# A change to a kernel

A Trainium2 kernel in Tile. Each change is traced through the code before it is run; then its result is given, and at the end why.

## The inputs

From the reference program:

~~~python
D_MODEL = 1024
BATCH = 1
SEQ = 512
DEPTH = 1
ATT_HEADS = 16
ATT_KV_HEADS = 2
ATT_HEAD_DIM = 64
WINDOW = 128
ATT_BLOCK = 128
SSD_EXPAND = 2
SSD_D_INNER = SSD_EXPAND * D_MODEL
SSD_HEAD_DIM = 64
SSD_HEADS = SSD_D_INNER // SSD_HEAD_DIM
SSD_GROUPS = 4
SSD_STATE = 128
SSD_CONV = 4
SSD_CHUNK = 128
FFN_HIDDEN = -(-8 * D_MODEL // (3 * 256)) * 256
LN_EPS = 1e-5
RMS_EPS = 1e-5
DEEPNORM_ALPHA = (2 * DEPTH) ** 0.25
DEEPNORM_BETA = (8 * DEPTH) ** -0.25
Q_DIM = ATT_HEADS * ATT_HEAD_DIM
KV_DIM = ATT_KV_HEADS * ATT_HEAD_DIM
BC_DIM = SSD_GROUPS * SSD_STATE
CONV_DIM = SSD_D_INNER + 2 * BC_DIM
IN_SIZES = (Q_DIM, KV_DIM, KV_DIM, SSD_D_INNER, SSD_D_INNER, BC_DIM, BC_DIM, SSD_HEADS, 2 * D_MODEL)
IN_DIM = sum(IN_SIZES)
kernel_name = 'hybrid_ssd_swa_sink_alibi_deepnorm'
~~~

The reference program's inputs, by name, type and shape:

~~~text
x: float32 [1, 512, 1024]
ln_in_g: float32 [1024]
ln_in_b: float32 [1024]
w_in: float32 [1, 1024, 8480]
conv_w: float32 [1, 4, 3072]
conv_b: float32 [1, 3072]
dt_bias: float32 [1, 32]
a_log: float32 [1, 32]
d_skip: float32 [1, 32]
ssd_norm_w: float32 [1, 2048]
att_sinks: float32 [1, 16]
w_ssd_out: float32 [1, 2048, 1024]
w_att_out: float32 [1, 1024, 1024]
w_mix_out: float32 [1, 1024, 1024]
ln_mix_g: float32 [1, 1024]
ln_mix_b: float32 [1, 1024]
w_ffn_gate: float32 [1, 1024, 2816]
w_ffn_up: float32 [1, 1024, 2816]
w_ffn_down: float32 [1, 2816, 1024]
ln_ffn_g: float32 [1, 1024]
ln_ffn_b: float32 [1, 1024]
~~~

## The kernel

This version passes the check below.

~~~python
from contextlib import ExitStack
from functools import partial
import numpy as np
import concourse.bass as bass
import concourse.tile as tile
from concourse import mybir
from concourse.masks import make_identity
from concourse._compat import with_exitstack
F32 = mybir.dt.float32
F32R = mybir.dt.float32r
I32 = mybir.dt.int32
AF = mybir.ActivationFunctionType
ALU = mybir.AluOpType
AX = mybir.AxisListType
P = 128
S = 512
D = 1024
NT = S // P
KD = D // P
NQ = 8
NG = 4
NH = 32
NF = 22
EPS = 1e-5
ALPHA = 2.0 ** 0.25
BIG = 1e30
LAST = 7
RAW = 4
F_ATT = (2.0, 2.0, 0.5, 5.5, 1.0)
F_SSD = ((6.0, 6.0, 6.0), (6.0, 6.0, 6.0), (6.0, 6.0, 6.0), (5.0, 5.0, 5.0))
F_END = (12.0, 4.0, 8.0)
U_K, U_V, U_Q = 0, 1, 2
U_XBC = 10
U_Z = 34
U_GA = 50
U_GB = 58
U_YB = 66
U_YA = 74
U_MIX = 90
U_FG = 98
U_FU = 120
U_FD = 142
N_UNITS = 164
C_CW = 0
C_CB = 96
C_DS = 120
C_NW = 136
C_DTB = 152
C_LN = 153
N_COLS = 201
@with_exitstack
def kernel_body(
    ctx: ExitStack,
    tc: tile.TileContext,
    x: bass.AP,
    wall: bass.AP,
    wdt: bass.AP,
    pcol: bass.AP,
    a_log: bass.AP,
    sinks: bass.AP,
    ln_in: bass.AP,
    ln_mix: bass.AP,
    ln_ffn: bass.AP,
    out: bass.AP,
):
    nc = tc.nc
    ctx.enter_context(tc.manual_schedule(engines={mybir.EngineType.PE}))
    PSUM = bass.MemoryType.PSUM
    def pool(name, bufs=1, **kw):
        return tc.tile_pool(name=name, bufs=bufs, reuse_waits="tile", **kw)
    def gap(pl, size):
        pl.tile([P, size // 4], F32, name="gap", tag=f"gap{size}")
    const = ctx.enter_context(pool("const"))
    wp = ctx.enter_context(pool("wp"))
    dram = ctx.enter_context(tc.tile_pool(name="dram", bufs=1, space=bass.MemoryType.DRAM))
    ident = const.tile([P, P], F32, name="ident")
    make_identity(nc, ident)
    tri = const.tile([P, P], F32, name="tri")
    nc.gpsimd.memset(tri, 1.0)
    nc.gpsimd.affine_select(
        out=tri, in_=tri, pattern=[[1, P]], compare_op=ALU.is_ge, fill=0.0,
        base=0, channel_multiplier=-1,
    )
    ones = const.tile([P, P], F32, name="ones")
    nc.gpsimd.memset(ones, 1.0)
    ones_r = const.tile([P, P], F32R, name="ones_r")
    nc.scalar.copy(out=ones_r, in_=ones)
    eps_t = const.tile([P, 1], F32, name="eps_t")
    nc.gpsimd.memset(eps_t, EPS)
    pc = const.tile([P, N_COLS], F32, name="pc")
    class Units:
        def __init__(self, order, ahead, slots):
            self.order, self.ahead, self.slots = order, ahead, slots
            self.raws, self.split, self.nload, self.nsplit, self.pos = {}, {}, 0, 0, 0
        def load(self, upto):
            while self.nload < min(upto, len(self.order)):
                w = wp.tile([P, D], F32, name="w_raw", tag="w_raw", bufs=RAW)
                nc.sync.dma_start(out=w, in_=wall[self.order[self.nload]])
                self.raws[self.nload] = w
                self.nload += 1
        def prepare(self, upto, eng=None, copy=None):
            while self.nsplit < min(upto, len(self.order)):
                self.load(self.nsplit + RAW)
                w = self.raws.pop(self.nsplit)
                slot = self.slots(self.nsplit, self.order[self.nsplit])
                if len(slot) == 2:
                    hi, lo = slot
                else:
                    pl, tag, bufs = slot
                    hi = pl.tile([P, D], F32R, name="w_hi", tag=tag + "h", bufs=bufs)
                    lo = pl.tile([P, D], F32R, name="w_lo", tag=tag + "l", bufs=bufs)
                (copy or nc.scalar.copy)(out=hi, in_=w)
                self.last = (eng or nc.vector).tensor_sub(out=lo, in0=w, in1=hi.bitcast(F32))
                self.split[self.nsplit] = (hi, lo)
                self.nsplit += 1
        def next(self, unit, kt=KD, ahead=None):
            assert self.order[self.pos] == unit, (self.pos, self.order[self.pos], unit)
            self.prepare(self.pos + (self.ahead if ahead is None else ahead))
            self.pos += 1
            return tuple(a.rearrange("p (k n) -> p k n", k=kt) for a in self.split.pop(self.pos - 1))
    def mm3(ps, lhs, rhs, start, stop):
        (lh, ll), (rh, rl) = lhs, rhs
        nc.tensor.matmul(ps, lh, rh, start=start, stop=False)
        nc.tensor.matmul(ps, lh, rl, start=False, stop=False)
        nc.tensor.matmul(ps, ll, rh, start=False, stop=stop)
    class Filler:
        def __init__(self):
            self.q, self.done, self.owed = [], set(), 0.0
        def add(self, name, gen):
            self.q.append((name, gen))
        def step(self):
            while self.q:
                name, gen = self.q[0]
                try:
                    next(gen)
                    return True
                except StopIteration:
                    self.q.pop(0)
                    self.done.add(name)
            return False
        def fill(self, us):
            self.owed += us / 0.65
            while self.owed >= 1.0 and self.step():
                self.owed -= 1.0
            self.owed = min(self.owed, 1.0)
        def need(self, name):
            while name not in self.done:
                if not self.step():
                    assert name in self.done, name
                self.owed -= 1.0
    def ln_stats(pl, src, between=None, cuts=(0, 512, 1024)):
        n = len(cuts) - 1
        st = pl.tile([P, 4, 6], F32, name="ln_st", tag="ln_st", bufs=2)[:, 0:n]
        for i in range(n):
            nc.vector.bn_stats(out=st[:, i], in_=src[:, cuts[i]:cuts[i + 1]])
            if i == 0 and between:
                between()
        mv = pl.tile([P, 2], F32, name="ln_mv", tag="ln_mv", bufs=3)
        nc.vector.bn_aggr(out=mv, in_=st)
        rs = pl.tile([P, 1], F32, name="ln_rs", tag="ln_rs", bufs=3)
        nc.scalar.activation(rs, mv[:, 1:2], AF.Sqrt, bias=eps_t, scale=1.0)
        return mv[:, 0:1], rs
    def normalize(src, mean, rs):
        nc.vector.tensor_scalar(
            out=src, in0=src, scalar1=mean, scalar2=rs, op0=ALU.subtract, op1=ALU.mult)
    def affine(src, dst, gb):
        first = nc.gpsimd.tensor_mul(dst, src, gb[:, 0])
        nc.gpsimd.tensor_add(dst, dst, gb[:, 1])
        return first
    def load_gb(gb, ap, eng=nc.sync):
        eng.dma_start(out=gb, in_=ap.unsqueeze(0).broadcast_to([P, 2, D]))
    def transposed_k(pp, f, srcs, k, ln, hi, lo, lo_eng, on_act=False, between=None):
        n = len(srcs) * P
        ps = pp.tile([P, n], F32, name="ps_tr", tag="ax")
        for i, t in enumerate(srcs):
            nc.tensor.transpose(ps[:, i * P:(i + 1) * P], t[:, k * P:(k + 1) * P], ident)
            if between:
                between(i)
        g = pc[:, C_LN + 16 * ln + k:C_LN + 16 * ln + k + 1]
        b = pc[:, C_LN + 16 * ln + 8 + k:C_LN + 16 * ln + 8 + k + 1]
        nc.scalar.activation(hi, ps, AF.Identity, bias=b, scale=g)
        if on_act:
            nc.scalar.activation(f, ps, AF.Identity, bias=b, scale=g)
        else:
            nc.vector.tensor_scalar(out=f, in0=ps, scalar1=g, scalar2=b, op0=ALU.mult, op1=ALU.add)
        return lo_eng.tensor_sub(out=lo, in0=f, in1=hi.bitcast(F32))
    def split_to(hi, lo, src):
        nc.scalar.copy(out=hi, in_=src)
        return nc.vector.tensor_sub(out=lo, in0=src, in1=hi.bitcast(F32))
    h_d = dram.tile([S, D], F32, name="h_d")
    a_d = dram.tile([P, P], F32, name="a_d")
    e_d = dram.tile([P, P], F32, name="e_d")
    def xbc(g):
        return [U_XBC + 16 + g, U_XBC + 20 + g] + [U_XBC + 4 * g + t for t in range(4)]
    x0 = xbc(0)
    order = [U_K, U_V, U_Q, U_Q + 1, U_Q + 2]
    for t in range(3, NQ):
        order += [x0.pop(0), U_Q + t]
    order += x0
    order += [U_GB + f for f in range(KD)]
    order += [U_YB + f for f in range(KD)]
    for g in range(NG):
        if g + 1 < NG:
            order += xbc(g + 1)
        order += [U_Z + 4 * g + t for t in range(4)]
        if g > 0:
            order += [U_YA + 4 * (g - 1) + i for i in range(4)]
    order += [U_GA + f for f in range(KD)] + [U_YA + 12 + i for i in range(4)]
    units = Units(
        order, 3, lambda i, u: (kv_w[:, 2 * i], kv_w[:, 2 * i + 1]) if i < 2 else (wp, "w_", 3))
    p1 = ctx.enter_context(ExitStack())
    ph1 = p1.enter_context(pool("ph1"))
    psA = p1.enter_context(tc.tile_pool(name="psA", bufs=3, space=PSUM, reuse_waits="tile"))
    psX = p1.enter_context(tc.tile_pool(name="psX", bufs=5, space=PSUM, reuse_waits="tile"))
    hT_hi = ph1.tile([P, KD, S], F32R, name="hT_hi")
    hT_lo = ph1.tile([P, KD, S], F32R, name="hT_lo")
    filler = Filler()
    fill, need = filler.fill, filler.need
    def axt(shape, name):
        return psX.tile(shape, F32, name=name, tag="ax")
    def acc_tile(name):
        return psA.tile([P, S], F32, name=name, tag="mm")
    def product(unit, a_hi, a_lo, evac):
        ps = acc_tile("ps_mm")
        hi, lo = units.next(unit)
        for k in range(KD):
            mm3(ps, (hi[:, k], lo[:, k]), (a_hi[:, k], a_lo[:, k]), k == 0, k == KD - 1)
            if k == KD - 1:
                evac(ps)
            yield
    def cols(t):
        return t.rearrange("p (g j c t) -> p g j c t", g=NG, j=2, c=NT)
    dtv = const.tile([P, P], F32, name="dtv")
    dec = const.tile([P, P], F32, name="dec")
    cdec = const.tile([P, P], F32, name="cdec")
    nac = const.tile([P, P], F32, name="nac")
    gap(const, 32)
    def dt_chain(dtr, ps):
        nc.scalar.activation(dtr, ps[0:NH], AF.Identity, bias=pc[0:NH, C_DTB:C_DTB + 1], scale=1.0)
        nc.vector.tensor_add(dtr, dtr, ps[NH:2 * NH])
        yield
        w = ph1.tile([P, 9 * P], F32, name="dt_w", tag="tB")
        xd, ee, ss, s2, pl, dA, acT, eT, ea = (w[:, i * P:(i + 1) * P] for i in range(9))
        ea = ea[:, 0:NH]
        pst = axt([P, NT, NH], "ps_dtT")
        for c in range(NT):
            nc.tensor.transpose(pst[:, c], dtr[:, c * P:(c + 1) * P], ident[0:NH, 0:NH])
        xd5 = cols(xd)
        pst5 = pst.rearrange("p c (g t j) -> p g j c t", g=NG, t=4)
        for g in range(NG):
            nc.vector.tensor_copy(xd5[:, g], pst5[:, g])
        nc.vector.scalar_tensor_tensor(out=ee, in0=xd, scalar=-1.0, in1=xd, op0=ALU.mult, op1=ALU.min)
        first = nc.scalar.activation(ee, ee, AF.Exp)
        nc.vector.tensor_scalar_add(ss, ee, 2.0)
        nc.vector.reciprocal(ss, ss)
        nc.vector.tensor_mul(ss, ss, ee)
        nc.vector.tensor_mul(s2, ss, ss)
        nc.vector.tensor_scalar_mul(pl, s2, 1.0 / 17.0)
        for n in range(7, 0, -1):
            nc.vector.scalar_tensor_tensor(
                out=pl, in0=pl, scalar=1.0 / (2 * n + 1), in1=s2, op0=ALU.add, op1=ALU.mult)
        nc.vector.scalar_tensor_tensor(out=pl, in0=pl, scalar=1.0, in1=ss, op0=ALU.add, op1=ALU.mult)
        nc.vector.tensor_scalar_max(xd, xd, 0.0)
        nc.vector.scalar_tensor_tensor(out=dtv, in0=pl, scalar=2.0, in1=xd, op0=ALU.mult, op1=ALU.add)
        with tc.issue_after(first.ins):
            nc.scalar.activation(ea, al_b, AF.Exp)
        ea5 = ea.rearrange("p (g t j) -> p g j t", g=NG, t=4)
        dA5, dt5 = cols(dA), cols(dtv)
        for g in range(NG):
            for j in range(2):
                nc.vector.scalar_tensor_tensor(
                    out=dA5[:, g, j], in0=dt5[:, g, j], scalar=-1.0,
                    in1=ea5[:, g, j].unsqueeze(1).broadcast_to([P, NT, 4]), op0=ALU.mult, op1=ALU.mult)
        yield
        ps1 = axt([P, P], "ps_ac")
        nc.tensor.matmul(ps1, tri, dA, start=True, stop=True)
        ps2 = axt([P, P], "ps_tot")
        nc.tensor.matmul(ps2, ones, dA, start=True, stop=True)
        ps3 = axt([P, P], "ps_acT")
        nc.tensor.matmul(ps3, dA, tri, start=True, stop=True)
        nc.vector.tensor_scalar_mul(nac, ps1, -1.0)
        nc.scalar.activation(cdec, ps2, AF.Exp)
        nc.vector.tensor_add(dec, ps2, nac)
        nc.scalar.activation(dec, dec, AF.Exp)
        nc.vector.tensor_copy(acT, ps3)
        nc.scalar.activation(eT, ps3, AF.Exp)
        nc.gpsimd.dma_start(out=a_d, in_=acT)
        nc.gpsimd.dma_start(out=e_d, in_=eT)
        yield
    xbc_t = {}
    def g_xbc(g, i):
        if i < 2:
            unit_i = 16 + 4 * i + g
            dst = ph1.tile([P, S], F32, name="bc_f", tag="bc", bufs=4)
        else:
            unit_i = 4 * g + i - 2
            dst = ph1.tile([P, S], F32, name="xs_f", tag="xs", bufs=8)
        xbc_t[g, i] = dst
        def evac(ps):
            acc = ph1.tile([P, S], F32, name="cacc", tag="cacc", bufs=2) if g > 0 else dst
            cw = C_CW + 4 * unit_i
            nc.scalar.activation(
                acc, ps, AF.Identity, bias=pc[:, C_CB + unit_i:C_CB + unit_i + 1], scale=pc[:, cw + 3:cw + 4])
            for d in range(1, 4):
                nc.vector.scalar_tensor_tensor(
                    out=acc[:, d:], in0=ps[:, :S - d], scalar=pc[:, cw + 3 - d:cw + 4 - d],
                    in1=acc[:, d:], op0=ALU.mult, op1=ALU.add)
            if g > 0:
                nc.scalar.activation(dst, acc, AF.Silu)
        yield from product(U_XBC + unit_i, hT_hi, hT_lo, evac)
    at_stack = ExitStack()
    at = at_stack.enter_context(pool("att", side="right"))
    x_sb = at.tile([P, NT, D], F32, name="x_sb", tag="attT_lo")
    kv_w = at.tile([P, 4, D], F32R, name="kv_w", tag="attT_hi")
    wdt_sb = at.tile([P, KD, NH], F32, name="wdt_sb")
    wdt_r = at.tile([P, KD, P], F32R, name="wdt_r")
    wdt_hi, wdt_lo = wdt_r[:, :, 0:NH], wdt_r[:, :, NH:2 * NH]
    nc.gpsimd.memset(wdt_r[:, :, 2 * NH:].bitcast(F32), 0.0)
    kd = [at.tile([P, 2, S], F32R, name=f"kd{i}") for i in range(2)]
    v_sb = at.tile([P, NT, P], F32, name="v_sb")
    q_t = {}
    def evac_q(t, ps):
        q_t[t] = at.tile([P, 2, S], F32R, name="q_f", tag="q_f", bufs=2)
        for j in range(2):
            own, other = (slice(64 * h, 64 * h + 64) for h in (j, 1 - j))
            nc.scalar.mul(out=q_t[t][own, j], in_=ps[own], mul=0.125)
            nc.vector.scalar_tensor_tensor(
                out=q_t[t][other, j], in0=ps[own], scalar=0.125, in1=q_t[t][own, j].bitcast(F32),
                op0=ALU.mult, op1=ALU.subtract)
    def g_q(t):
        yield from product(U_Q + t, hT_hi, hT_lo, lambda ps: evac_q(t, ps))
    def g_gb(f):
        yield from product(
            U_GB + f, hT_hi, hT_lo, lambda ps: nc.scalar.copy(out=tB[:, f], in_=ps))
    def g_yb(f):
        yield from product(
            U_YB + f, attT_hi, attT_lo,
            lambda ps: nc.vector.tensor_tensor(out=tB[:, f], in0=tB[:, f], in1=ps, op=ALU.mult))
    def scores(t):
        kv, q = t // 4, q_t[t]
        bp = at.tile([P, 2, 2, P], F32, name="bp", tag="bp", bufs=2)
        with tc.issue_after(dve_ins.ins):
            for j in range(2):
                nc.vector.tensor_scalar_mul(bp[:, j], relm, -(2.0 ** (-0.5 * (2 * t + j + 1))))
        sc = at.tile([P, 2, NT, P], F32, name="sc", tag="sc", bufs=2)
        for j in range(2):
            for half in range(2):
                ps = axt([P, 2, 2, P], "ps_sc")
                for i in range(2):
                    n = 2 * half + i
                    ks = slice(max(n - 1, 0) * P, (n + 1) * P)
                    def keys(a):
                        return a.unsqueeze(1).broadcast_to([a.shape[0], 2, P]) if n == 0 else a
                    nc.tensor.matmul(
                        ps[:, i], q[:, j, n * P:(n + 1) * P], keys(kd[kv][:, 0, ks]), start=True, stop=False)
                    nc.tensor.matmul(
                        ps[:, i], q[:, j, n * P:(n + 1) * P], keys(kd[kv][:, 1, ks]), start=False, stop=True)
                nb = slice(1 - half, 2)
                nc.vector.copy_predicated(
                    out=ps[:, nb, 1], mask=beyond.unsqueeze(1).broadcast_to([P, 1 + half, P]), data=ps[:, nb, 0])
                nc.vector.tensor_tensor(
                    out=sc[:, j, 2 * half:2 * half + 2], in0=ps[:, :, 1],
                    in1=bp[:, j, 1].unsqueeze(1).broadcast_to([P, 2, P]) if half else bp[:, j], op=ALU.add)
            if j == 0:
                yield
        nm = at.tile([P, 2, NT], F32, name="nm", tag="nm", bufs=2)
        nc.vector.tensor_reduce(out=nm, in_=sc, op=ALU.max, axis=AX.X, negate=True)
        sk = slice(2 * t, 2 * t + 2)
        nc.vector.tensor_tensor(
            out=nm, in0=nm, in1=nsnk[:, sk].unsqueeze(2).broadcast_to([P, 2, NT]), op=ALU.min)
        es = at.tile([P, 2, NT], F32, name="es", tag="es", bufs=2)
        nc.vector.tensor_tensor(
            out=es, in0=nm, in1=snk[:, sk].unsqueeze(2).broadcast_to([P, 2, NT]), op=ALU.add)
        nc.scalar.activation(es, es, AF.Exp)
        sm = at.tile([P, 2, NT], F32, name="sm", tag="sm", bufs=2)
        for j in range(2):
            for n in range(NT):
                a = sc[:, j, n]
                last_exp[0] = nc.scalar.activation(
                    a, a, AF.Exp, bias=nm[:, j, n:n + 1], scale=1.0, accum_out=sm[:, j, n:n + 1])
        nc.vector.tensor_add(sm, sm, es)
        nc.vector.reciprocal(sm, sm)
        for j in range(2):
            nc.gpsimd.tensor_tensor(
                out=sc[:, j], in0=sc[:, j], in1=sm[:, j].unsqueeze(2).broadcast_to([P, NT, P]), op=ALU.mult)
        att_p[t] = sc
        yield
    att_p, last_exp = {}, [None]
    def weighted_values(t):
        kv, sc = t // 4, att_p.pop(t)
        pT = at.tile([P, 2, 7, P], F32, name="pT", tag="pT", bufs=1)
        for j in range(2):
            ps = axt([P, NT, P], "ps_pt")
            for n in range(NT):
                nc.tensor.transpose(ps[:, n], sc[:, j, n], ident)
            nc.scalar.copy(out=pT[:, j, 1::2], in_=ps[:, 1:])
            nc.gpsimd.affine_select(
                out=pT[:, j, 1::2], in_=pT[:, j, 1::2], pattern=[[0, NT - 1], [-1, P]], compare_op=ALU.is_ge,
                fill=0.0, base=-1, channel_multiplier=1)
            nc.vector.tensor_tensor(
                out=pT[:, j, 0::2], in0=ps, in1=tri.unsqueeze(1).broadcast_to([P, NT, P]), op=ALU.mult)
            yield
        ps = axt([P, S], "ps_o")
        for n in (0, 2, 1, 3):
            w = min(2, NT - n)
            for j in range(2):
                nc.tensor.matmul(
                    ps[64 * j:64 * j + 64, n * P:(n + w) * P], v_sb[:, n, kv * 64:kv * 64 + 64],
                    pT[:, j, 2 * n:2 * n + w].rearrange("p b k -> p (b k)"),
                    start=(n == 0), stop=(n == NT - 1))
        split_to(attT_hi[:, t], attT_lo[:, t], ps)
        yield
    x0 = [(0, i) for i in range(6)]
    filler.add("q1", g_q(1))
    filler.add("q2", g_q(2))
    for t in range(3, NQ):
        filler.add(("x",) + x0[0], g_xbc(*x0.pop(0)))
        filler.add(f"q{t}", g_q(t))
    filler.add("x0", g_xbc(*x0.pop(0)))
    for f in range(KD):
        filler.add("gb", g_gb(f))
    rel_i = at.tile([P, 2, P], I32, name="rel_i")
    relm = at.tile([P, 2, P], F32, name="relm")
    beyond = at.tile([P, P], I32, name="beyond")
    def keep(a, past, fill):
        sign = 1 if past else -1
        nc.gpsimd.affine_select(
            out=a, in_=a, pattern=[[sign, P]], compare_op=ALU.is_ge, fill=fill, base=-int(past),
            channel_multiplier=-sign)
    nc.gpsimd.iota(rel_i, pattern=[[P, 2], [-1, P]], base=0, channel_multiplier=1)
    nc.gpsimd.tensor_copy(relm, rel_i)
    keep(relm[:, 0], False, 0.0)
    keep(relm[:, 1], True, 0.0)
    nc.gpsimd.tensor_add(relm[:, 1], relm[:, 1], relm[:, 0])
    keep(relm[:, 0], False, BIG)
    nc.gpsimd.memset(beyond.bitcast(F32), 1.0)
    keep(beyond.bitcast(F32), True, 0.0)
    for ti in range(NT):
        for o in range(2 if ti == 0 else 1):
            os = slice(o * 512, (o + 1) * 512) if ti == 0 else slice(0, D)
            nc.sync.dma_start(out=x_sb[:, ti, os], in_=x[ti * P:(ti + 1) * P, os])
    nc.sync.dma_start(out=wdt_sb, in_=wdt)
    nc.sync.dma_start(out=pc, in_=pcol)
    units.load(3)
    w = []
    ps_warm = acc_tile("ps_warm")[:, 0:P]
    ps = [axt([P, S], "ps_dt"), axt([P, S], "ps_k"), acc_tile("ps_v"), acc_tile("ps_q")]
    f_t = at.tile([P, 3, S], F32, name="f_t", tag="pT")
    x_t = [x_sb[:, ti] for ti in range(NT)]
    def warm_up(n):
        for _ in range(n):
            nc.tensor.transpose(ps_warm, ident, ident)
    def hT_tile(k, **kw):
        return transposed_k(psX, f_t[:, k % 3], x_t, k, 0, hT_hi[:, k], hT_lo[:, k], nc.vector, **kw)
    with tc.manual_schedule(engines={mybir.EngineType.DVE, mybir.EngineType.Activation}):
        nc.scalar.activation(at.tile([P, 1], F32, name="root"), eps_t, AF.Sqrt)
        warm_up(40)
        nmr = at.tile([P, NT + 1], F32, name="nmr")
        def row_scale(ti, mean, rs):
            nc.vector.reciprocal(rs, rs)
            nc.vector.scalar_tensor_tensor(
                out=nmr[:, ti:ti + 1], in0=mean, scalar=-1.0, in1=rs, op0=ALU.mult, op1=ALU.mult)
            nc.scalar.activation(x_t[ti], x_t[ti], AF.Identity, bias=nmr[:, ti:ti + 1], scale=rs)
        def act_stats(src):
            junk = f_t.rearrange("p a b -> p (a b)")[:, 0:D]
            mv = at.tile([P, 2], F32, name="ln_mv", tag="ln_mv", bufs=3)
            nc.scalar.activation(junk, src, AF.Identity, scale=1.0 / D, accum_out=mv[:, 0:1])
            nm = nmr[:, NT:NT + 1]
            nc.scalar.mul(out=nm, in_=mv[:, 0:1], mul=-1.0)
            nc.scalar.activation(junk, src, AF.Square, bias=nm, accum_out=mv[:, 1:2])
            rs = at.tile([P, 1], F32, name="ln_rs", tag="ln_rs", bufs=3)
            nc.scalar.activation(rs, mv[:, 1:2], AF.Sqrt, bias=eps_t, scale=1.0 / D)
            return mv[:, 0:1], rs
        row_scale(0, *ln_stats(at, x_t[0]))
        st1 = act_stats(x_t[1])
        st2 = ln_stats(at, x_t[2])
        st3 = ln_stats(at, x_t[3], partial(row_scale, 1, *st1))
        nc.vector.reciprocal(st2[1], st2[1])
        normalize(x_t[2], *st2)
        nc.vector.reciprocal(st3[1], st3[1])
        for a in (slice(0, 256), slice(256, D)):
            normalize(x_t[3][:, a], *st3)
        units.prepare(1)
        hT_tile(0, between=lambda i: warm_up(8 * (i < 3)))
        nc.scalar.copy(out=wdt_hi, in_=wdt_sb)
        nc.vector.tensor_sub(out=wdt_lo, in0=wdt_sb, in1=wdt_hi.bitcast(F32))
        units.prepare(2)
        hT_tile(1)
        units.prepare(3)
        w += [units.next(u, ahead=0) for u in (U_K, U_V, U_Q)]
        def part(k, o, a, b):
            nc.tensor.matmul(ps[o], w[o - 1][a][:, k], (hT_hi, hT_lo)[b][:, k],
                             start=k + a + b == 0, stop=k == KD - 1 and b == 1)
        def part_dt(k, b):
            nc.tensor.matmul(ps[0], wdt_r[:, k], (hT_hi, hT_lo)[b][:, k],
                             start=k + b == 0, stop=k == KD - 1 and b == 1)
        for o, a, b in ((1, 0, 0), (1, 1, 0), (2, 0, 0), (1, 0, 1), (2, 0, 1)):
            part(0, o, a, b)
        part_dt(0, 0)
        part_dt(0, 1)
        part(0, 2, 1, 0)
        for k in range(KD):
            if k > 0:
                for o in (1, 2):
                    for a in range(2):
                        part(k, o, a, 0)
                part_dt(k, 0)
                if k == 1:
                    part(0, 3, 0, 0)
                    part(0, 3, 0, 1)
                part(k, 3, 0, 0)
                part_dt(k, 1)
                for o in (1, 2):
                    part(k, o, 0, 1)
                if k == 1:
                    part(0, 3, 1, 0)
                part(k, 3, 1, 0)
                part(k, 3, 0, 1)
            if k + 2 < KD:
                dve_ins = hT_tile(k + 2)
            if k in (3, 5):
                units.prepare(4 + k // 5)
    for ti in range(NT):
        nc.gpsimd.dma_start(out=h_d[ti * P:(ti + 1) * P], in_=x_sb[:, ti])
    al_b = at.tile([P, NH], F32, name="al_b")
    snk = at.tile([P, 16], F32, name="snk")
    nsnk = at.tile([P, 16], F32, name="nsnk")
    gap(at, 320)
    nc.sync.dma_start(out=al_b, in_=a_log.unsqueeze(0).broadcast_to([P, NH]))
    nc.sync.dma_start(out=snk, in_=sinks.unsqueeze(0).broadcast_to([P, 16]))
    with tc.issue_after(dve_ins.ins):
        nc.vector.tensor_scalar_mul(nsnk, snk, -1.0)
    dtc = dt_chain(at.tile([NH, S], F32, name="dtr"), ps[0])
    next(dtc)
    def evac_k(kv):
        own = slice(64 * kv, 64 * kv + 64)
        for half in (own, slice(64 - 64 * kv, 128 - 64 * kv)):
            nc.scalar.copy(out=kd[kv][half, 0], in_=ps[1][own])
            nc.vector.tensor_sub(out=kd[kv][half, 1], in0=ps[1][own], in1=kd[kv][own, 0].bitcast(F32))
    evac_k(0)
    evac_q(0, ps[3])
    vT = at.tile([P, S], F32, name="vT", tag="pT")
    nc.scalar.copy(out=vT, in_=ps[2])
    evac_k(1)
    fill(2.6)
    psv = axt([P, NT, P], "ps_vt")
    for c in range(NT):
        nc.tensor.transpose(psv[:, c], vT[:, c * P:(c + 1) * P], ident)
    nc.vector.tensor_copy(v_sb, psv)
    fill(4.5)
    s0 = scores(0)
    next(s0)
    fill(2.5)
    next(s0)
    fill(6.0)
    tB = ph1.tile([P, KD, S], F32, name="tB", tag="tB")
    attT_hi = at.tile([P, NQ, S], F32R, name="attT_hi", tag="attT_hi")
    attT_lo = at.tile([P, NQ, S], F32R, name="attT_lo", tag="attT_lo")
    gap(at, 288)
    for t in range(NQ):
        if t + 1 < NQ:
            need(f"q{t + 1}")
            s1 = scores(t + 1)
            next(s1)
            fill(F_ATT[0])
            next(s1)
        else:
            s1 = None
            fill(F_ATT[0])
        fill(F_ATT[1])
        if t in (1, 3):
            next(dtc)
        wv = weighted_values(t)
        next(wv)
        fill(F_ATT[2])
        next(wv)
        fill(F_ATT[3])
        next(wv)
        fill(F_ATT[4])
    need("gb")
    while any(n == "gb" for n, _ in filler.q):
        filler.step()
    with tc.issue_after(last_exp[0].ins):
        for f in range(KD):
            nc.scalar.activation(tB[:, f], tB[:, f], AF.Sigmoid)
        for i in range(6):
            nc.scalar.activation(xbc_t[0, i], xbc_t[0, i], AF.Silu)
    for f in range(KD):
        filler.add("yb", g_yb(f))
    need("gb")
    while "yb" not in filler.done or any(n == "yb" for n, _ in filler.q):
        filler.step()
    at_stack.close()
    ya_stack = p1.enter_context(ExitStack())
    l2 = ya_stack.enter_context(pool("l2"))
    yacc = l2.tile([P, KD, S], F32, name="yacc")
    ssd_stack = ExitStack()
    sd = ssd_stack.enter_context(pool("ssd", side="right"))
    ar = a_d.rearrange("(g j c t) l -> g c j (t l)", g=NG, j=2, c=NT)
    er = e_d.rearrange("(g j c t) l -> g c j (t l)", g=NG, j=2, c=NT)
    dt5, dec5, cd5, nac5 = cols(dtv), cols(dec), cols(cdec), cols(nac)
    z_t, y_t, yn_t, L_t, E_t, a_t, h_t = {}, {}, {}, {}, {}, {}, {}
    def ssd_pre(i):
        g, c = divmod(i, NT)
        L = sd.tile([P, 2, 4, P], F32, name="L", tag="L", bufs=3)
        L_t[i] = L
        nc.sync.dma_start(
            out=L.rearrange("p j t l -> p j (t l)"),
            in_=ar[g, c].unsqueeze(0).broadcast_to([P, 2, 4 * P]))
        if c > 0:
            E = sd.tile([P, 4, P], F32, name="E", tag="E", bufs=2)
            E_t[i] = E
            for j in range(2):
                nc.sync.dma_start(
                    out=E[64 * j:64 * j + 64].rearrange("p t l -> p (t l)"),
                    in_=er[g, c, j].unsqueeze(0).broadcast_to([64, 4 * P]))
        for j in range(2):
            nc.gpsimd.tensor_tensor(
                out=L[:, j], in0=L[:, j], in1=nac5[:, g, j, c].unsqueeze(2).broadcast_to([P, 4, P]), op=ALU.add)
        Lf = L.rearrange("p j t l -> p (j t) l")
        nc.gpsimd.affine_select(
            out=Lf, in_=Lf, pattern=[[0, 8], [1, P]], compare_op=ALU.is_ge, fill=-BIG,
            base=0, channel_multiplier=-1)
        nc.scalar.activation(L, L, AF.Exp)
    def ssd_a(i):
        g, c = divmod(i, NT)
        cs = slice(c * P, (c + 1) * P)
        b_f, c_f = xbc_t[g, 0], xbc_t[g, 1]
        xs = [xbc_t[g, 2 + t] for t in range(4)]
        if c == 0:
            y = sd.tile([P, 4, S], F32, name="y_g", tag="y_g", bufs=1)
            y_t[g] = y
            for t in range(4):
                nc.scalar.mul(out=y[:, t], in_=xs[t], mul=pc[:, C_DS + 4 * g + t:C_DS + 4 * g + t + 1])
        L = L_t[i]
        ps = axt([P, P], "ps_cb")
        nc.tensor.matmul(ps, b_f[:, cs], c_f[:, cs], start=True, stop=True)
        cb = sd.tile([P, P], F32, name="cb", tag="cb", bufs=2)
        nc.scalar.copy(out=cb, in_=ps)
        Lf = L.rearrange("p j t l -> p (j t) l")
        nc.vector.tensor_tensor(out=Lf, in0=Lf, in1=cb.unsqueeze(1).broadcast_to([P, 8, P]), op=ALU.mult)
        ps = axt([P, 4, 2, 64], "ps_x")
        for t in range(4):
            nc.tensor.transpose(ps[:, t].rearrange("p j d -> p (j d)"), xs[t][:, cs], ident)
        X = sd.tile([P, 4, 2, 64], F32, name="X", tag="X", bufs=2)
        for j in range(2):
            nc.vector.tensor_tensor(
                out=X[:, :, j], in0=ps[:, :, j],
                in1=dt5[:, g, j, c].unsqueeze(2).broadcast_to([P, 4, 64]), op=ALU.mult)
        bt = Xd = None
        if c < NT - 1:
            ps = axt([P, P], "ps_bt")
            nc.tensor.transpose(ps, b_f[:, cs], ident)
            bt = sd.tile([P, P], F32, name="bt", tag="bt", bufs=2)
            nc.scalar.copy(out=bt, in_=ps)
            Xd = sd.tile([P, 4, 2, 64], F32, name="Xd", tag="Xd", bufs=2)
            for j in range(2):
                nc.gpsimd.tensor_tensor(
                    out=Xd[:, :, j], in0=X[:, :, j],
                    in1=dec5[:, g, j, c].unsqueeze(2).broadcast_to([P, 4, 64]), op=ALU.mult)
        a_t[i] = (X, bt, Xd)
    def ssd_b(i):
        g, c = divmod(i, NT)
        cs = slice(c * P, (c + 1) * P)
        y, c_f, L = y_t[g], xbc_t[g, 1], L_t.pop(i)
        X, bt, Xd = a_t.pop(i)
        h_prev = h_t.pop(g, None)
        if c < NT - 1:
            pss = axt([P, 4, 2, 64], "ps_st")
            nc.tensor.matmul(
                pss.rearrange("p t j d -> p (t j d)"), bt, Xd.rearrange("p t j d -> p (t j d)"),
                start=True, stop=True)
            h = sd.tile([P, 4, 2, 64], F32, name="h_st", tag="h_st", bufs=2)
            h_t[g] = h
            if c == 0:
                nc.scalar.copy(out=h, in_=pss)
            else:
                for j in range(2):
                    nc.gpsimd.tensor_tensor(
                        out=h[:, :, j], in0=h_prev[:, :, j],
                        in1=cd5[:, g, j, c].unsqueeze(2).broadcast_to([P, 4, 64]), op=ALU.mult)
                nc.vector.tensor_add(h, h, pss)
        if c > 0:
            pso = axt([P, 4, P], "ps_yo")
            for t in range(4):
                nc.tensor.matmul(
                    pso[:, t], h_prev[:, t].rearrange("p j d -> p (j d)"), c_f[:, cs], start=True, stop=True)
            yo = sd.tile([P, 4, P], F32, name="yo", tag="tmp", bufs=3)
            nc.vector.tensor_mul(yo, pso, E_t.pop(i))
            nc.gpsimd.tensor_add(y[:, :, cs], y[:, :, cs], yo)
        yield
        psd = axt([P, 4, P], "ps_yd")
        for t in range(4):
            for j in range(2):
                nc.tensor.matmul(
                    psd[64 * j:64 * j + 64, t], X[:, t, j], L[:, j, t], start=True, stop=True)
        nc.vector.tensor_add(y[:, :, cs], y[:, :, cs], psd)
        yield
    def g_z(g, t):
        def evac(ps):
            z = sd.tile([P, S], F32, name="z", tag="z", bufs=4)
            nc.scalar.activation(z, ps, AF.Silu)
            z_t[g, t] = z
        yield from product(U_Z + 4 * g + t, hT_hi, hT_lo, evac)
    def gate_norm(g):
        y = y_t[g]
        sq = sd.tile([P, S], F32, name="sq", tag="sq")
        for t in range(4):
            nc.vector.tensor_mul(y[:, t], y[:, t], z_t.pop((g, t)))
            if t == 0:
                nc.scalar.square(out=sq, in_=y[:, t])
            else:
                s1 = sd.tile([P, S], F32, name="s1", tag="tmp", bufs=3)
                nc.scalar.square(out=s1, in_=y[:, t])
                nc.gpsimd.tensor_add(sq, sq, s1)
        sqr = [sd.tile([P, S], F32R, name="sqr", tag="tmp", bufs=3) for _ in range(2)]
        split_to(*sqr, sq)
        yield
        ps = axt([P, S], "ps_ms")
        for i in range(2):
            nc.tensor.matmul(ps, ones_r, sqr[i], start=i == 0, stop=i == 1)
        nc.scalar.activation(sq, ps, AF.Sqrt, bias=eps_t, scale=1.0 / 512.0)
        nc.vector.reciprocal(sq, sq)
        yield
        yh = l2.tile([P, 4, S], F32R, name="yh", tag="yh", bufs=1)
        yl = l2.tile([P, 4, S], F32R, name="yl", tag="yl", bufs=1)
        for t in range(4):
            i = 4 * g + t
            nc.vector.scalar_tensor_tensor(
                out=y[:, t], in0=y[:, t], scalar=pc[:, C_NW + i:C_NW + i + 1], in1=sq,
                op0=ALU.mult, op1=ALU.mult)
            split_to(yh[:, t], yl[:, t], y[:, t])
        yn_t[g] = (yh, yl)
        yield
    def g_ya(g, i, evac):
        ps = [acc_tile("ps_mm"), acc_tile("ps_mm")]
        hi, lo = units.next(U_YA + 4 * g + i, 4)
        yh, yl = yn_t[g]
        for u in range(2):
            us = slice(u * P, (u + 1) * P)
            for k in range(4):
                mm3(ps[u], (hi[:, k, us], lo[:, k, us]), (yh[:, k], yl[:, k]), k == 0, k == 3)
                if k == 3:
                    evac(2 * i + u, ps[u])
                yield
    def evac_ya(g):
        def evac(f, ps):
            if g == 0:
                nc.scalar.copy(out=yacc[:, f], in_=ps)
            else:
                nc.vector.tensor_add(yacc[:, f], yacc[:, f], ps)
        return evac
    sga = {}
    def g_ga(f):
        def evac(ps):
            sga[f] = ph1.tile([P, S], F32, name="sga", tag="xs", bufs=8)
            nc.scalar.activation(sga[f], ps, AF.Sigmoid)
            nc.gpsimd.tensor_mul(yacc[:, f], yacc[:, f], sga[f])
            nc.gpsimd.tensor_add(yacc[:, f], yacc[:, f], tB[:, f])
        yield from product(U_GA + f, hT_hi, hT_lo, evac)
    def add_stage(g):
        if g + 1 < NG:
            for i in range(6):
                filler.add(f"x{g + 1}", g_xbc(g + 1, i))
        for t in range(4):
            filler.add(f"z{g}{t}", g_z(g, t))
        if g > 0:
            for i in range(4):
                filler.add(f"ya{g - 1}{i}", g_ya(g - 1, i, evac_ya(g - 1)))
        if g == NG - 1:
            for f in range(KD):
                filler.add(f"ga{f}", g_ga(f))
    def all_done(prefix):
        while any(str(n).startswith(prefix) for n, _ in filler.q):
            filler.step()
    ssd_pre(0)
    ssd_pre(1)
    ssd_a(0)
    fill(4.0)
    norm = iter(())
    for i in range(NG * NT):
        g, c = divmod(i, NT)
        if c == 0 and g > 0:
            norm = gate_norm(g - 1)
            next(norm)
        if c == 0:
            add_stage(g)
        f0, f1, f2 = F_SSD[g]
        if i + 2 < NG * NT:
            ssd_pre(i + 2)
        if i + 1 < NG * NT:
            if c == NT - 1:
                all_done(f"x{g + 1}")
            ssd_a(i + 1)
        fill(f0)
        b = ssd_b(i)
        next(b)
        go = c > 0 or g == NG - 1
        fill(f1)
        if go:
            next(norm, None)
        next(b)
        fill(f2)
        if go:
            next(norm, None)
        if c == NT - 1:
            all_done(f"z{g}")
            if g > 0:
                all_done(f"ya{g - 1}")
    norm = gate_norm(NG - 1)
    next(norm)
    fill(F_END[0])
    next(norm)
    fill(F_END[1])
    next(norm)
    fill(F_END[2])
    gap(sd, 480)
    ssd_stack.close()
    r3s = ExitStack()
    r3 = r3s.enter_context(pool("r3", side="right"))
    mT_hi = r3.tile([P, KD, S], F32R, name="mT_hi")
    mT_lo = r3.tile([P, KD, S], F32R, name="mT_lo")
    def evac_mix(f, ps):
        s = sga.pop(f)
        nc.vector.tensor_mul(s, s, ps)
        nc.vector.tensor_add(s, s, yacc[:, f])
        last_lo[0] = split_to(mT_hi[:, f], mT_lo[:, f], s)
    last_lo = [None]
    all_done("ga")
    for i in range(4):
        filler.add("e", g_ya(3, i, evac_mix))
    all_done("e")
    p1.close()
    order = [U_MIX + k for k in range(KD)] + [U_MIX, U_FG, U_FU, U_FG + 1, U_FU + 1]
    for f in range(2, NF):
        order += [U_FG + f, U_FU + f, U_FD + f - 2]
    order += [U_FD + NF - 2, U_FD, U_FD + NF - 1] + [U_FD + f for f in range(1, NF)]
    ph2 = ctx.enter_context(pool("ph2"))
    units = Units(
        order, 3,
        lambda i, u: (ph2, "wf_", 4) if 4 <= i < 8 or U_FG <= u < U_FD or 0 < len(order) - i - 3 <= 4
        else (wp, "w_", 3))
    h2 = ph2.tile([P, NT, D], F32, name="h2")
    h2T_hi = ph2.tile([P, KD, S], F32R, name="h2T_hi")
    h2T_lo = ph2.tile([P, KD, S], F32R, name="h2T_lo")
    psn = ctx.enter_context(ExitStack())
    psX = psn.enter_context(tc.tile_pool(name="psN", bufs=2, space=PSUM, side="right"))
    psm = ctx.enter_context(ExitStack())
    ps0 = psm.enter_context(tc.tile_pool(name="psM0", bufs=3, space=PSUM, reuse_waits="tile"))
    ps1 = psm.enter_context(tc.tile_pool(name="psM1", bufs=3, space=PSUM, reuse_waits="tile"))
    gb1 = ph2.tile([P, 2, D], F32, name="gb1", tag="ln_gb")
    load_gb(gb1, ln_in, nc.scalar)
    res = []
    for ti in range(NT):
        hr = r3.tile([P, D], F32, name="h_r", tag="h_r", bufs=4)
        nc.scalar.dma_start(out=hr, in_=h_d[ti * P:(ti + 1) * P])
        first = affine(hr, hr, gb1)
        if ti == 0:
            tc.add_manual_dep(
                first.ins, last_lo[0].ins.name,
                mybir.DependencyInfo(mybir.DependencyClass.Sync, mybir.DependencyReason.DATA), reason="ports")
        res.append(hr)
    def h2T_tile(half, k, **kw):
        cs = slice(256 * half, 256 * half + 256)
        return transposed_k(
            psX, r3.tile([P, 256], F32, name="ln_f", tag="ln_f", bufs=3), [res[2 * half], res[2 * half + 1]], k, 1,
            h2T_hi[:, k, cs], h2T_lo[:, k, cs], nc.gpsimd, **kw)
    mix_w = []
    for half in range(2):
        toks = (2 * half, 2 * half + 1)
        acc = {}
        for ti in toks:
            acc[ti] = [pp.tile([P, S], F32, name="ps_mix", tag="mm")
                       for pp in ((ps1, ps1), (ps0, ps0), (ps1, ps0), (ps1, ps1))[ti]]
        for step in range(KD):
            if half == 0:
                mix_w.append(units.next(U_MIX + step, 2, ahead=min(3, KD - step)))
            elif step == KD - 1:
                mix_w[0] = units.next(U_MIX, 2, ahead=0)
            k = (4, 5, 6, 7, 1, 2, 3, 0)[step] if half else step
            hi, lo = mix_w[k]
            for ti in toks:
                ts = slice(ti * P, (ti + 1) * P)
                for o in range(2):
                    mm3(acc[ti][o], (mT_hi[:, k, ts], mT_lo[:, k, ts]), (hi[:, o], lo[:, o]),
                        step == 0, step == KD - 1)
            if half == 1:
                if step >= 4:
                    units.prepare(KD + 2 * step - 6)
                if 3 <= step < 7:
                    h2T_tile(0, 2 * (step - 3))
                    h2T_tile(0, 2 * (step - 3) + 1)
        for ti in toks:
            hr = res[ti]
            for o in range(2):
                os = slice(o * 512, (o + 1) * 512)
                nc.vector.scalar_tensor_tensor(
                    out=hr[:, os], in0=hr[:, os], scalar=ALPHA, in1=acc[ti][o], op0=ALU.mult, op1=ALU.add)
            mean, rs = ln_stats(r3, hr)
            nc.vector.reciprocal(rs, rs)
            normalize(hr, mean, rs)
    psm.close()
    psF = ctx.enter_context(tc.tile_pool(name="psF", bufs=4, space=PSUM, reuse_waits="tile"))
    def ff_product(ps, w, cs, between=None):
        hi, lo = w
        for k in range(KD):
            mm3(ps[:, cs], (hi[:, k], lo[:, k]), (h2T_hi[:, k, cs], h2T_lo[:, k, cs]), k == 0, k == KD - 1)
            if between:
                between(k)
    h2T_next = iter(range(KD))
    def second_half(k):
        nonlocal h2T_last
        if k % 2:
            h2T_last = h2T_tile(1, next(h2T_next))
    h2T_last = None
    gb2 = ph2.tile([P, 2, D], F32, name="gb2", tag="ln_gb")
    load_gb(gb2, ln_mix)
    first = []
    for i, u in enumerate((U_FG, U_FU, U_FG + 1, U_FU + 1)):
        first.append((psF.tile([P, S], F32, name="ps_ff", tag="mm"), units.next(u, ahead=4 - i)))
    for i, (ps, w) in enumerate(first):
        ff_product(ps, w, slice(0, 256), second_half if i > 1 else None)
    for ps, w in first:
        ff_product(ps, w, slice(256, 512))
    with tc.issue_after(h2T_last.ins):
        for ti in range(NT):
            affine(res[ti], h2[:, ti], gb2)
    psn.close()
    gap(r3, 96)
    r3s.close()
    psD = ctx.enter_context(tc.tile_pool(name="psD", bufs=4, space=PSUM, reuse_waits="tile"))
    r4 = ctx.enter_context(pool("r4", side="right"))
    hB_hi = r4.tile([P, NF, S // 2], F32R, name="hB_hi")
    hB_lo = r4.tile([P, NF, S // 2], F32R, name="hB_lo")
    gb3 = ph2.tile([P, 2, D], F32, name="gb3", tag="ln_gb")
    load_gb(gb3, ln_ffn)
    hA = {}
    def hidden(f, pg, pu):
        sg = r4.tile([P, S], F32, name="sgf", tag="sgf", bufs=2)
        nc.scalar.activation(sg, pg, AF.Silu)
        nc.vector.tensor_mul(sg, sg, pu)
        hA_hi = r4.tile([P, S // 2], F32R, name="hA_hi", tag="hA_hi", bufs=3)
        hA_lo = r4.tile([P, S // 2], F32R, name="hA_lo", tag="hA_lo", bufs=3)
        split_to(hA_hi, hA_lo, sg[:, 0:256])
        split_to(hB_hi[:, f], hB_lo[:, f], sg[:, 256:512])
        hA[f] = (hA_hi, hA_lo)
    def down(ps, hl, f, o, wd, end=NF):
        hi, lo = wd
        mm3(ps, hl, (hi[:, o], lo[:, o]), f == 0, f == end - 1)
    def cut(hl, i):
        return tuple(a[:, i * P:(i + 1) * P] for a in hl)
    def residual(ti, y, os, acc):
        nc.vector.scalar_tensor_tensor(
            out=y[:, os], in0=h2[:, ti, os], scalar=ALPHA, in1=acc, op0=ALU.mult, op1=ALU.add)
    def final(ti, acc=None, y=None, cuts=(0, 512, 1024)):
        if acc:
            y = r4.tile([P, D], F32, name="y_o", tag="y_o", bufs=2)
            for o in range(2):
                residual(ti, y, slice(o * 512, (o + 1) * 512), acc[o])
        mean, rs = ln_stats(r4, y, cuts=cuts)
        nc.vector.reciprocal(rs, rs)
        for c0, c1 in zip(cuts, cuts[1:]):
            os = slice(c0, c1)
            nc.vector.scalar_tensor_tensor(
                out=y[:, os], in0=y[:, os], scalar=mean, in1=gb3[:, 0, os], op0=ALU.subtract, op1=ALU.mult)
            nc.vector.scalar_tensor_tensor(
                out=y[:, os], in0=y[:, os], scalar=rs, in1=gb3[:, 1, os], op0=ALU.mult, op1=ALU.add)
            nc.sync.dma_start(out=out[ti * P:(ti + 1) * P, os], in_=y[:, os])
    accA = [[psD.tile([P, S], F32, name="ps_da", tag="dn") for _ in range(2)] for _ in range(2)]
    def down_a(f):
        wd = units.next(U_FD + f, 2)
        hl = hA.pop(f)
        for i in range(2):
            for o in range(2):
                down(accA[i][o], cut(hl, i), f, o, wd)
    def down_b(f):
        wd = units.next(U_FD + f, 2)
        for i in range(2):
            for o in range(2):
                down(accB[i][o], cut((hB_hi[:, f], hB_lo[:, f]), i), f, o, wd, NF - LAST if i + o == 2 else NF)
    hidden(0, first[0][0], first[1][0])
    hidden(1, first[2][0], first[3][0])
    for f in range(2, NF):
        pss = []
        for u in (U_FG, U_FU):
            ps = psF.tile([P, S], F32, name="ps_ff", tag="mm")
            ff_product(ps, units.next(u + f), slice(0, S))
            pss.append(ps)
        hidden(f, *pss)
        down_a(f - 2)
    down_a(NF - 2)
    accB = [[psF.tile([P, S], F32, name="ps_db", tag="mm") for _ in range(2)] for _ in range(2)]
    down_b(0)
    down_a(NF - 1)
    for f in range(1, NF - LAST):
        down_b(f)
        if f in (4, 9):
            final(f // 5, accA[f // 5])
    last = [(f, units.next(U_FD + f, 2, ahead=LAST - f + NF - LAST)) for f in range(NF - LAST, NF)]
    y3 = r4.tile([P, D], F32, name="y_o", tag="y_o", bufs=2)
    residual(3, y3, slice(512, 1024), accB[1][1])
    for i, o in ((0, 0), (0, 1), (1, 0)):
        for f, wd in last:
            down(accB[i][o], cut((hB_hi[:, f], hB_lo[:, f]), i), f, o, wd)
        if o == 1:
            final(2, accB[0])
    residual(3, y3, slice(0, 512), accB[1][0])
    for cs in (slice(0, 256), slice(256, 512)):
        ps = psD.tile([P, 256], F32, name="ps_end", tag="dn")
        for f, wd in last:
            mm3(ps, cut((hB_hi[:, f], hB_lo[:, f]), 1), [a[:, 1, cs] for a in wd], f == NF - LAST, f == NF - 1)
        ys = y3[:, 512 + cs.start:512 + cs.stop]
        nc.vector.tensor_add(ys, ys, ps)
    final(3, y=y3, cuts=(0, 512, 768, 1024))
    gap(r4, 96)
_INS = ['x', 'wall', 'wdt', 'pcol', 'a_log', 'sinks', 'ln_in', 'ln_mix', 'ln_ffn']
_OUTS = [((512, 1024), 'float32')]
def _layout(inp):
    a = {k: np.asarray(v) for k, v in inp.items()}
    w_in = a['w_in'][0]
    def tiles(w, k):
        n = 1024 // k
        kk = w.shape[0] // P
        return w.reshape(kk // k, k, P, w.shape[1] // n, n).transpose(0, 3, 2, 1, 4).reshape(-1, P, 1024)
    o = 0
    part = {}
    for name, size in (('q', 1024), ('k', 128), ('v', 128), ('z', 2048), ('xs', 2048), ('b', 512),
                       ('c', 512), ('dt', 32), ('ga', 1024), ('gb', 1024)):
        part[name] = w_in[:, o:o + size]
        o += size
    wall = np.concatenate(
        [tiles(part[n], 8) for n in ('k', 'v', 'q', 'xs', 'b', 'c', 'z', 'ga', 'gb')]
        + [tiles(a['w_att_out'][0], 8), tiles(a['w_ssd_out'][0], 4), a['w_mix_out'][0].reshape(8, P, 1024),
           tiles(a['w_ffn_gate'][0], 8), tiles(a['w_ffn_up'][0], 8), a['w_ffn_down'][0].reshape(22, P, 1024)])
    wdt = part['dt'].reshape(8, P, 32).transpose(1, 0, 2)
    cw = a['conv_w'][0].reshape(4, 24, P).transpose(2, 1, 0).reshape(P, 96)
    cb = a['conv_b'][0].reshape(24, P).T
    ds = np.repeat(a['d_skip'][0].reshape(16, 2), 64, axis=1).T
    nw = a['ssd_norm_w'][0].reshape(16, P).T
    dtb = np.tile(a['dt_bias'][0], 4).reshape(P, 1)
    lns = [a['ln_in_g'], a['ln_in_b'], a['ln_mix_g'][0], a['ln_mix_b'][0], a['ln_ffn_g'][0], a['ln_ffn_b'][0]]
    pcol = np.concatenate([cw, cb, ds, nw, dtb] + [v.reshape(8, P).T for v in lns], axis=1)
    return {
        'x': a['x'][0], 'wall': wall, 'wdt': wdt, 'pcol': pcol, 'a_log': a['a_log'][0],
        'sinks': a['att_sinks'][0],
        'ln_in': np.stack([a['ln_in_g'], a['ln_in_b']]),
        'ln_mix': np.stack([a['ln_mix_g'][0], a['ln_mix_b'][0]]),
        'ln_ffn': np.stack([a['ln_ffn_g'][0], a['ln_ffn_b'][0]]),
    }
def kernel(**inputs):
    import numpy as _np
    import concourse.bacc as _bacc
    import concourse.tile as _tile
    from concourse import mybir as _mybir
    from concourse.bass_utils import run_bass_kernel_spmd as _run
    laid = _layout(inputs)
    nc = _bacc.Bacc("TRN2", target_bir_lowering=False, num_devices=1)
    arrays, args = {}, []
    for name in _INS:
        a = _np.ascontiguousarray(laid[name])
        arrays[f"in_{name}_dram"] = a
        args.append(nc.dram_tensor(f"in_{name}_dram", a.shape, _mybir.dt.from_np(a.dtype), kind="ExternalInput").ap())
    for i, (shape, dtype) in enumerate(_OUTS):
        dt = _mybir.dt.from_np(_np.dtype(dtype))
        args.append(nc.dram_tensor(f"out_{i}_dram", shape, dt, kind="ExternalOutput").ap())
    with _tile.TileContext(nc) as tc:
        kernel_body(tc, *args)
    r = _run(nc, [arrays], core_ids=[0])
    got = tuple(r.results[0][f"out_{i}_dram"] for i in range(len(_OUTS)))
    return got[0].reshape(1, 512, 1024)
~~~

## The check

Each version is built for the chip and then run in the instruction-level simulator with its race detector on. The run must end, and the outputs must be finite and agree with the reference within bounds. A version can fail by a data race, a semaphore race, a deadlock, NaN or inf, wrong values, a read of memory that it has not written, or a refusal by the build. The simulator fills memory that was never written with NaN and refuses most reads of bytes that still belong to an earlier tile. Tile gives a tile its slot at its first write; tiles of one tag take their slots in the order in which the code first writes them, while other ready work may be reordered; a deadlock over slots is found when the kernel is built.

## Change 1, to the kernel above

~~~diff
--- before.py
+++ after.py
@@ -481,7 +481,7 @@
         for a in (slice(0, 256), slice(256, D)):
             normalize(x_t[3][:, a], *st3)
         units.prepare(1)
-        hT_tile(0, between=lambda i: warm_up(8 * (i < 3)))
+        hT_tile(0, between=lambda i: warm_up(36 * (i == 0)))
         nc.scalar.copy(out=wdt_hi, in_=wdt_sb)
         nc.vector.tensor_sub(out=wdt_lo, in0=wdt_sb, in1=wdt_hi.bitcast(F32))
         units.prepare(2)
@@ -615,13 +615,12 @@
                     out=E[64 * j:64 * j + 64].rearrange("p t l -> p (t l)"),
                     in_=er[g, c, j].unsqueeze(0).broadcast_to([64, 4 * P]))
         for j in range(2):
-            nc.gpsimd.tensor_tensor(
-                out=L[:, j], in0=L[:, j], in1=nac5[:, g, j, c].unsqueeze(2).broadcast_to([P, 4, P]), op=ALU.add)
+            for t in range(4):
+                nc.scalar.activation(L[:, j, t], L[:, j, t], AF.Exp, bias=nac5[:, g, j, c, t:t + 1], scale=1.0)
         Lf = L.rearrange("p j t l -> p (j t) l")
         nc.gpsimd.affine_select(
-            out=Lf, in_=Lf, pattern=[[0, 8], [1, P]], compare_op=ALU.is_ge, fill=-BIG,
+            out=Lf, in_=Lf, pattern=[[0, 8], [1, P]], compare_op=ALU.is_ge, fill=0.0,
             base=0, channel_multiplier=-1)
-        nc.scalar.activation(L, L, AF.Exp)
     def ssd_a(i):
         g, c = divmod(i, NT)
         cs = slice(c * P, (c + 1) * P)
@@ -860,6 +859,8 @@
                 first.ins, last_lo[0].ins.name,
                 mybir.DependencyInfo(mybir.DependencyClass.Sync, mybir.DependencyReason.DATA), reason="ports")
         res.append(hr)
+    gb2 = ph2.tile([P, 2, D], F32, name="gb2", tag="ln_gb")
+    load_gb(gb2, ln_mix, nc.gpsimd)
     def h2T_tile(half, k, **kw):
         cs = slice(256 * half, 256 * half + 256)
         return transposed_k(
@@ -913,8 +914,6 @@
         if k % 2:
             h2T_last = h2T_tile(1, next(h2T_next))
     h2T_last = None
-    gb2 = ph2.tile([P, 2, D], F32, name="gb2", tag="ln_gb")
-    load_gb(gb2, ln_mix)
     first = []
     for i, u in enumerate((U_FG, U_FU, U_FG + 1, U_FU + 1)):
         first.append((psF.tile([P, S], F32, name="ps_ff", tag="mm"), units.next(u, ahead=4 - i)))
~~~

### Trace

1. The hunks in order.
 - Hunk 1: `hT_tile(0, ...)` changes its warm-up from 8, 8, 8, 0 transposes to 36, 0, 0, 0. It touches `ps_warm` (psA, tag "mm") and `ps_tr` (psX, tag "ax").
 - Hunk 2: in `ssd_pre`, the GpSimd add of `nac5` and the single Exp over `L` become eight ScalarE Exps with a bias. The affine_select now comes after Exp with fill 0.0. It touches tag "L" (3 slots) and `nac`.
 - Hunk 3: `gb2` (tag "ln_gb", one slot) is created and loaded after the four `gb1` affines, on the GpSimd queue.
 - Hunk 4: the old `gb2` load on sync is removed.

2. Hunk 1. Does a larger burst exceed a buffer or race? `warm_up` writes `ps_warm = acc_tile("ps_warm")[:, 0:P]`, reading only `ident`. psA has three slots, filled by ps_warm, ps_v and ps_q, so the bank is distinct from `ps_tr`. All writers are TensorE, and the matmul queue completes in program order. The count rises from 24 to 36, and `range(0)` is empty for i = 1..3. Closed by `for _ in range(n)`.

3. Hunk 2, operand shapes. `cols` gives [P, g, j, c, t], so `nac5[:, g, j, c, t:t + 1]` is [P, 1] at column 32g + 16j + 4c + t. For i=0, j=1, t=3 that is column 19. For i=15 (g=3, c=3), j=1, t=3 it is 127. In a middle trip, i=6 (g=1, c=2), j=0, t=1 gives 41. The old broadcast paired the same t with `L[:, j, t]`. The bias is fp32 in SBUF on 128 partitions, legal for ScalarE, which computes func(scale*in + bias). `nac` is fully written by `nc.vector.tensor_scalar_mul(nac, ps1, -1.0)` on the third `next(dtc)`, at t=3.

4. Hunk 2, ordering. DMA writes all of `L`; eight ACT instructions each overwrite 128 disjoint columns; GpSimd selects over `Lf`; VectorE multiplies it in `ssd_a`. These are tile accesses, so Tile adds the waits. At i=3 the tag reuses the slot of i=0, whose last reader is `ssd_b(0)`. The program calls `ssd_pre(3)` in trip i=1, after `ssd_b(0)` has been issued, so no cycle arises.

5. Hunk 2, values. What does Exp see below the diagonal? `dA` is -dt times exp(a_log), negative. `matmul(ps1, tri, dA)` makes prefix sums a, and `nac` is -a at partition s. `L` holds a_l, so the argument is a_l - a_s. For l >= s it is at most 0. For l < s it is the positive sum of dt*A over s - l tokens, at most 127 of them. Formerly `fill=-BIG` replaced those entries before Exp. Now they enter Exp raw.

6. Does that exceed fp32? Exp overflows near 88.7. Partition 127, column 0 spans 127 tokens, so dt*A averaging 0.70 suffices. dt is softplus of a projection plus bias. With A up to 16, a mean dt of only 0.044 reaches the limit. The drawn values of `dt_bias` and `a_log` are not printed. With ordinary state-space draws, some of 32 heads over four chunks would pass it. The finding is inf written by the Exp into `L`.

7. Is inf carried to the output? The select replaces each entry with l < s by 0.0 instead of multiplying, so 0*inf never forms. Kept entries are exp of nonpositive numbers. The later `Lf` times `cb` is therefore finite. The output would be right, but the inf still appears on the way, in what an ACTIVATE writes and GpSimd reads.

8. Hunks 3 and 4. `gb1` and `gb2` share one slot. The first write of `gb2` waits for the reads in `affine(hr, hr, gb1)`. Those eight ops precede the DMA on the GpSimd queue, and Tile tracks the release. Could that block? The affines wait on `h_r` loads, and the first of them also on `last_lo[0]`, a VectorE split issued earlier. Neither waits on `gb2`. `h2T_tile` subtracts on GpSimd follow and need nothing from it. `gb2` is next read in `affine(res[ti], h2[:, ti], gb2)`, after the load. `gb3` takes the slot later still. The source repeats across partitions with no cast, legal for a GpSimd-issued DMA. No space is added.

9. Weighing. Ordering, slots and shapes close. The one exposed change is the Exp on unmasked positive differences, which overflows if the decay within a chunk exceeds 88. The select hides it from the output, so the failure depends on the drawn decay and on inf counting on the way. The forecast is non-finite values at the first chunks of `ssd_pre`.

Verdict before the run: it produces NaN or inf (chance of passing: 42 in 100).

### Result

The version produced NaN or inf.

~~~text
NonfiniteError: dt.float32@L_2165_set:[[1024, 128], [1, 128]]_acted has 8 nonfinite elements, 0.048828125%
~~~

## Trying a fix

Step 5 found it: the message's pattern, row step 1024 and 128 columns, is one `L[:, j, t]` Exp; its 8 nonfinite elements of 16384 give 0.048828125%. The repair must fill with `-BIG` before the eight biased Exps, since a select afterwards cannot prevent the overflow.

~~~diff
--- before.py
+++ after.py
@@ -615,11 +615,11 @@
                     out=E[64 * j:64 * j + 64].rearrange("p t l -> p (t l)"),
                     in_=er[g, c, j].unsqueeze(0).broadcast_to([64, 4 * P]))
+        Lf = L.rearrange("p j t l -> p (j t) l")
+        nc.gpsimd.affine_select(
+            out=Lf, in_=Lf, pattern=[[0, 8], [1, P]], compare_op=ALU.is_ge, fill=-BIG,
+            base=0, channel_multiplier=-1)
         for j in range(2):
             for t in range(4):
                 nc.scalar.activation(L[:, j, t], L[:, j, t], AF.Exp, bias=nac5[:, g, j, c, t:t + 1], scale=1.0)
-        Lf = L.rearrange("p j t l -> p (j t) l")
-        nc.gpsimd.affine_select(
-            out=Lf, in_=Lf, pattern=[[0, 8], [1, P]], compare_op=ALU.is_ge, fill=0.0,
-            base=0, channel_multiplier=-1)
     def ssd_a(i):
         g, c = divmod(i, NT)
~~~

Kept entries enter Exp as nonpositive differences. Masked ones enter as `-BIG` plus a finite bias, which stays hugely negative and gives 0. The order becomes DMA, GpSimd select, eight ScalarE Exps, VectorE multiply, all tracked by Tile, and no tile or byte is added. The remaining risk is a fault hidden by the stopped run, chiefly in the earlier `gb2` load on the GpSimd queue, whose slot must wait for the `gb1` affines; it looks small. Chance of passing: 90 in 100.

The patched version passed the check.

The run confirms the cure; the patched version was not run on a chip. The eight biased Exps stay and the GpSimd add stays out. Given up is the Exp before the select, so each Exp waits for GpSimd again. The warm-up and `gb2` hunks passed only together with it, so neither is proven alone. "must fill with `-BIG`" is too strong: another fill negative enough to give 0 would also do, and so would a cap at 0 on the argument before Exp, with the select to 0.0 kept after it.

## Why change 1 failed

The rule is the check's: an activation may not write NaN or inf, even where a later instruction overwrites it. Before the change these lines were protected by their order, the select with `fill=-BIG` and then Exp.

By the code, the failing version's select replaces the masked entries rather than multiplying them, before `ssd_a` reads `L`, so the outputs would likely stay right on a chip. That is not run.

The trace in hindsight. The forecast was right. Steps 5 to 7 decided it and hold. Recounted: columns 19, 127 and 41, 24 against 36 transposes, 88.7/127 = 0.70 and 88.7/(127*16) = 0.044 all hold. Step 6 rested on a guess about the drawn decay, and step 9's "first chunks" is a guess that the message does not confirm. The result settles both doubts of step 9: the decay is large enough, and an inf on the way counts. The patched version keeps the warm-up and `gb2` changes and passes, which agrees with steps 2 and 8.

To carry over. When a mask is moved from before an Exp to after it, bound the Exp's argument over the entries to be discarded, because this check inspects the Exp's own output even where a later select overwrites it.
